# A change to a kernel

A Trainium2 kernel in Tile. Each change is traced through the code before it is run; then its result is given, and at the end why.

## The inputs

From the reference program:

~~~python
D_MODEL = 1024
BATCH = 1
SEQ = 512
DEPTH = 2
GRID_W = 64
CTX_LEN = 256
HEAD_DIM = 64
A_HEADS = 8
A_KV_HEADS = 2
A_WINDOW = 128
A_BLOCK = 128
B_HEADS = 8
NA_ROWS = 8
NA_COLS = 16
QA_W = A_HEADS * HEAD_DIM
KVA_W = A_KV_HEADS * HEAD_DIM
QKVB_W = B_HEADS * HEAD_DIM
EVEN_SPLITS = (QA_W, QA_W + KVA_W, QA_W + 2 * KVA_W, QA_W + 2 * KVA_W + QKVB_W, QA_W + 2 * KVA_W + 2 * QKVB_W)
EVEN_IN = QA_W + 2 * KVA_W + 3 * QKVB_W
EVEN_OUT = (A_HEADS + B_HEADS) * HEAD_DIM
C_HEADS = 16
C_Q_RANK = 384
C_KV_RANK = 256
C_NOPE = 64
C_ROPE = 32
C_V = 64
C_IN = C_Q_RANK + C_KV_RANK + C_ROPE
C_OUT = C_HEADS * C_V
Q_BLOCK = 128
D_FF = 4 * D_MODEL
N_EVEN = (DEPTH + 1) // 2
N_ODD = DEPTH // 2
ROPE_THETA = 10000.0
NORM_EPS = 1e-6
NEG_INF = -1e30
kernel_name = 'hybrid_prefix_dit_block'
~~~

The reference program's inputs, by name, type and shape:

~~~text
x: float32 [1, 512, 1024]
c: float32 [1, 1024]
ctx: float32 [1, 256, 1024]
c_ctx: float32 [1024]
ada_w: float32 [2, 1024, 6144]
ada_b: float32 [2, 6144]
norm_mix: float32 [2, 1024]
norm_mlp: float32 [2, 1024]
mlp_w1: float32 [2, 1024, 4096]
mlp_w2: float32 [2, 4096, 1024]
e_w_in: float32 [1, 1024, 2304]
e_w_out: float32 [1, 1024, 1024]
a_q_norm: float32 [1, 64]
a_k_norm: float32 [1, 64]
a_sink: float32 [1, 8]
b_q_norm: float32 [1, 64]
b_k_norm: float32 [1, 64]
b_rpb: float32 [1, 8, 15, 31]
o_w_in: float32 [1, 1024, 672]
o_qa_norm: float32 [1, 384]
o_kva_norm: float32 [1, 256]
o_w_uq: float32 [1, 384, 1536]
o_w_ukv: float32 [1, 256, 2048]
o_qn_nope: float32 [1, 64]
o_qn_rope: float32 [1, 32]
o_kn_nope: float32 [1, 64]
o_kn_rope: float32 [1, 32]
o_w_out: float32 [1, 1024, 1024]
~~~

## The kernel

This version passes the check below. Parts that the changes do not touch are left out, as marked.

~~~python
from collections import defaultdict
from contextlib import ExitStack
import numpy as np
import concourse.bass as bass
import concourse.tile as tile
from concourse import mybir
from concourse._compat import with_exitstack
F32 = mybir.dt.float32
F32R = mybir.dt.float32r
BF16 = mybir.dt.bfloat16
AF = mybir.ActivationFunctionType
ALU = mybir.AluOpType
# ... lines 13 to 15 left out
NT = NL + NCX
# ... lines 17 to 156 left out
class Side:
    def __init__(self, clock, g):
        self.clock, self.g = clock, g
        self.wants = next(g, None)
    def step(self, force=False):
        if self.wants is None:
            return False
        est = begins(self.clock, self.wants)
        if not force and (est is None or est > self.clock.t["pe"] + 0.1):
            return False
        self.wants = next(self.g, None)
        return True
    def finish(self):
        while self.step(True):
            pass
# ... lines 172 to 227 left out
):
    nc = tc.nc
    ctx.enter_context(tc.manual_schedule())
    ck = Clock()
    pe, act, dve, pool = (Engine(e, n, ck) for e, n in (
        (nc.tensor, "pe"), (nc.scalar, "act"), (nc.vector, "dve"), (nc.gpsimd, "pool")))
    sp = Engine(nc.sync, "sp", ck)
# ... lines 235 to 241 left out
    def area(tag):
        return big if tag in ("A", "B", "x") else late
    def ring(p, tag, n, shape, dtype=F32):
        return Ring(ck, p, [f"{tag}{i}" for i in range(n)], shape, dtype)
    def banks(*ids):
        return Ring(ck, pp, [f"b{i}" for i in ids], [128, 512])
# ... lines 248 to 254 left out
    sqs, qgs = lazy("sq", 2, [128, NT]), lazy("qg", 5, [128, NT])
# ... lines 256 to 291 left out
    class Weights:
# ... lines 293 to 307 left out
        def pump(self, force=False, eng=None):
            while self.loaded and self.his.ready() is not None and (
                    force or ck.done(self.loaded[0][0]) <= ck.t["pe"]):
# ... lines 311 to 330 left out
    def pick(n, psum):
        a = ck.t["act"] + 0.19 + n / 1200
        d = ck.t["dve"] + 0.07 + n / (960 if psum else 1920)
# ... lines 334 to 340 left out
    def pick2(n):
        d = ck.t["dve"] + 0.07 + n / 960
        p = ck.t["pool"] + 0.3 + 2.3 * n / 1000
# ... lines 344 to 438 left out
    def ada_stream(bank, mring, rows_, parts):
        steps = [(layer, j, e, k) for layer, j in parts for e in range(2) for k in range(8)]
        W.spare = 1
        yield [lambda: len(W.raws.free) > 0]
        nxt = ada_load(W.raws, *steps[0])
        ps = None
        for i, (layer, j, e, k) in enumerate(steps):
            raw = nxt
            yield [raw] + ([bank] if ps is None else [])
            if ps is None:
                ps = bank.get(f"ada_ps{layer}{j}")
            ada_mm(ps, e, k, raw)
            W.raws.put(raw)
            if i + 1 < len(steps):
                nxt = ada_load(W.raws, *steps[i + 1])
            if k == 7 and e == 1:
                yield [rows_]
                yield from ada_finish(ps, mring, rows_, layer, j)
                bank.put(ps)
                ps = None
        W.spare = 0
        W.load()
# ... lines 461 to 498 left out
    class Fold:
# ... lines 500 to 522 left out
        def stat(self):
# ... lines 524 to 531 left out
            self.r = qgs().get(f"fr_{self.name}")
# ... lines 533 to 539 left out
        def free(self):
            qgs().put(self.r)
# ... lines 542 to 614 left out
    def values(halves, M, O, P, PT, RB, sums):
        for hf in halves:
# ... lines 617 to 620 left out
            def pv(ci):
# ... lines 622 to 626 left out
                PT.put(pts.pop(ci))
            for ci in range(nch):
                kn, v, b0, nb, cs = hf.chunks[ci]
                w = nb * 128
                yield [M, PT] + hf.p
# ... lines 632 to 636 left out
                pts[ci] = PT.get(f"pt_{hf.name}{ci}")
# ... lines 638 to 669 left out
    def gemms(jobs, M):
        for job in jobs:
            yield [job.ready]
            yield from job.gemm(M)
            job.done = True
    def preps(jobs, M):
        for job in jobs:
# ... lines 677 to 679 left out
    def finishes(jobs, M):
        for job in jobs:
# ... lines 682 to 733 left out
    def square(dst, src):
        n = src.free_size()
        if ck.t["act"] + 0.19 + n / 1200 < ck.t["pool"] + 0.3 + 2.3 * n / 1000:
# ... lines 737 to 749 left out
    def mixer0(hh, hl, ap, oT):
        S, O, M, A = banks(0, 1, 2), banks(3), banks(4, 5, 6), banks(7)
        P = ring(ap, "P", 3, [128, 2, 648])
        PT = ring(ap, "PT", 3, [128, 512])
# ... lines 754 to 771 left out
        jobs, halves, named, finished = [], [], {}, []
# ... lines 773 to 936 left out
        jobs.append(kva)
        jobs += [Unit(u, [("q", 2, r_qa, None, 0)] * 2) for u in ("qa01", "qa23")]
# ... lines 939 to 982 left out
        def na_pair(i):
# ... lines 984 to 986 left out
            class KQ(Unit):
# ... lines 988 to 995 left out
                def prep(self, M):
                    if i == 0:
                        BT.free.append((ck.used(tab), "z1"))
                    yield [lambda: "toep" in box, BT]
                    box["b"] = BT.get(f"bt{i}")
                    for h in range(2):
                        bt = box["b"][:, h]
                        th = box["toep"][:, h * 480:h * 480 + 256].rearrange("p (r k j) -> p k r j", r=8, k=4)
                        for o0, k0, kn in ((0, 0, 4), (256, 1, 3), (448, 0, 3)):
                            v4 = lambda t: t[:, o0:o0 + kn * 64].rearrange("p (k r j) -> p k r j", k=kn, r=8)
                            pool.tensor_tensor(v4(bt), th[:, k0:k0 + kn], v4(nmask), op=ALU.add)
                    TO.put(box["toep"])
                    yield from super().prep(M)
            jobs.append(KQ(kn_, [("k", 3, None, g_kb, 8), ("q", 2, None, g_qb, 4)]))
            jobs.append(V(i, box))
            kk = lambda h: (named[kn_, 0][h], named[kn_, 0][2])
            q = lambda: named[kn_, 1]
            def cemit(blocks):
                def emit(h, c):
                    for b, n in enumerate(blocks):
                        qk(c[:, b, :], h, q(), n * 128, *kk(h), NL, NCX)
                return emit
            def local(f):
                def emit(h, s):
                    o, loc = 0, []
                    for b in range(2):
                        n = 2 * f + b
                        w = nkey[n]
                        qk(s[:, o:o + w], h, q(), n * 128, *kk(h), key0[n], w)
                        loc.append((s[:, o:o + w], b, w, box["b"][:, h, boff[n]:boff[n] + w]))
                        o += w
                    return loc
                return emit
            vs = lambda c, kn: LazyV(lambda h: box["v"][0:kn, c, 64 * h:64 * h + 64])
            ready = lambda: (kn_, 1) in named
            ctxc = [(128, vs(5 + c, 128), 0, 2, [c * 128] * 2) for c in range(2)]
            for f in range(2):
                ns = (2 * f, 2 * f + 1)
                chunks = list(ctxc)
                for c, (c0, kn) in enumerate(((0, 64), (64, 128), (192, 128), (320, 128), (448, 64))):
                    bl = [n for n in ns if key0[n] <= c0 and c0 + kn <= key0[n] + nkey[n]]
                    if bl:
                        chunks.append((kn, vs(c, kn), bl[0] - ns[0], len(bl), [256 + c0 - key0[n] for n in bl]))
                def dst(o, r, f=f):
                    d = oT[:, 4 + i, 0:NL].rearrange("p (r c j) -> p c r j", r=8, c=4)
                    v = lambda t: t.rearrange("p (c r j) -> p c r j", c=2, r=8)
                    dve.tensor_tensor(d[:, 2 * f:2 * f + 2], v(o), v(r), op=ALU.mult)
                def sdone(f=f):
                    if f == 1:
                        BT.put(box["b"])
                halves.append(Half(f"b{i}{f}", cemit(ns), [local(f)], chunks, dst, ready, sdone))
                halves[-1].vready = lambda: vn_ in named
            def dstc(o, r):
                dve.tensor_tensor(oT[:, 4 + i, NL:NT], o, r, op=ALU.mult)
            def sdonec():
                for ti in range(2):
                    for t in named[kn_, ti]:
                        QK.put(t)
            def vdonec():
                VF.put(box["v"])
                finished.append(4 + i)
            halves.append(Half(f"bc{i}", cemit((4, 5)), [], ctxc, dstc, ready, sdonec, vdonec))
            halves[-1].vready = lambda: vn_ in named
        for i in range(4):
            window_pair(i)
        for i in range(4):
            na_pair(i)
        wt = [W.take(f"kva_{j}") for j in range(2)]
        w = kva.weights(wt)
        six = banks(0, 1, 2, 3, 4, 5)
        ps = [six.get(f"g_kva{b}", [128, 256]) for b in range(6)]
        for k in range(8):
            for b in range(6):
                mm3t(ps[b], ha(k, b), w(k), k == 0, k == 7)
            if k == 3:
                W.release(wt[0])
        W.release(wt[1])
        for b in range(3):
            kva.evac(b, [ps[2 * b], ps[2 * b + 1]])
        dve.tensor_copy(wmask_b, wm)
        SQ.put(wm)
# ... lines 1077 to 1083 stand in the diff
            yield [lambda: bool(lateP), M.need(4)]
            for r in (S, S, S, O):
                slot = min(M.free)
                M.free.remove(slot)
                r.free.append(slot)
        lr = big.tile([128, 2, 3072], F32R, tag="A", name="lr")
        kb = big.tile([128, 8, NT], F32R, tag="B", name="kb")
        zt = late.tile([128, 4096], F32, tag="oT1", name="zt")
        zq = zt[:, 0:1536].rearrange("p (k t) -> p k t", k=3)
        zkv = zt[:, 1536:3072].rearrange("p (k t) -> p k t", k=2)
        rope = zt[:, 3072:4096].rearrange("p (a t) -> p a t", a=2)
        act.dma_start(rope[64:96], rope96_in)
        tab = late.tile([128, 640], F32, tag="rope", name="ropeq")
        act.dma_start(tab, ropeq_in)
        qcos, qsin = tab[:, 0:128].rearrange("p (b d) -> p b d", b=4), tab[:, 128:].rearrange("p (x d) -> p x d", d=32)
        cq = tuple(lr[:, s, 0:1536].rearrange("p (k t) -> p k t", k=3) for s in range(2))
        ckv = tuple(lr[:, s, 1536:3072].rearrange("p (k t) -> p k t", k=2) for s in range(2))
        named, jobs, fins, halves, lateP = {}, [], [], [], {}
        sq_, qg_ = sqs(), qgs()
        R = slice(64, 96)
        a3 = (fold.hh, fold.hl)
        class Low(Wide):
            def __init__(self, name, k, nk, z, dst, gcol, rank, segs, sh):
                super().__init__(name, a3, segs)
                self.k, self.nk, self.z, self.dst, self.gcol, self.rank, self.sh = k, nk, z, dst, gcol, rank, sh
            def begin(self):
                yield [qg_]
                self.t, self.b = qg_.get(f"lt_{self.name}"), []
            def evac(self, ps, seg):
                fold.evac(ps, seg, self.t, self.b)
                z = self.z[:, self.k]
                for si, t0, n, o in seg[2]:
                    act.activation(z[:, t0:t0 + n], self.t[:, t0:t0 + n], AF.Identity, bias=self.b[0][:, si:si + 1])
            def finish(self, M):
                T = self.dst[0].shape[2]
                z = self.z[:, self.k]
                qg_.put(self.t)
                yield [sq_]
                sq = sq_.get(f"lsq_{self.name}")
                act.activation(sq[:, 0:T], z, AF.Square)
                if self.k == 0:
                    self.sh["acc"] = sq
                    return
                acc = self.sh["acc"]
                dve.tensor_tensor(acc[:, 0:T], acc[:, 0:T], sq[:, 0:T], op=ALU.add)
                sq_.put(sq)
                if self.k < self.nk - 1:
                    return
                yield [acc, M]
                st = M.get(f"lst_{self.name}", [128, 16])
                stats(st, acc, 0, 1, T // 128)
                sq_.put(acc)
                box = []
                yield from rsq([(st[:, 0:T // 128], 0, 1.0 / self.rank)], T // 128, self.name, box)
                M.put(st)
                for t0, n in SEG[:1 + (T == NT)]:
                    yield [box[0], M]
                    r = M.get(f"lr_{self.name}{t0}")
                    spread(r, box[0], t0, n)
                    for k in range(self.nk):
                        z = self.z[:, k, t0:t0 + n]
                        dve.scalar_tensor_tensor(z, z, gains_sb[:, self.gcol + k:self.gcol + k + 1], r[:, 0:n],
                                                 op0=ALU.mult, op1=ALU.mult)
                        split(self.dst[0][:, k, t0:t0 + n], self.dst[1][:, k, t0:t0 + n], z)
                    M.put(r)
                named[self.name] = True
        class Rot(Wide):
            def __init__(self):
                super().__init__("oi5", a3, fold.segs())
            def begin(self):
                yield [qg_]
                self.t, self.b = qg_.get("kr_t"), []
            def evac(self, ps, seg):
                fold.evac(ps, seg, self.t, self.b)
                for si, t0, n, o in seg[2]:
                    act.activation(self.t[R, t0:t0 + n], self.t[R, t0:t0 + n], AF.Identity,
                                   bias=self.b[0][R, si:si + 1])
            def gemm(self, M):
                yield from super().gemm(M)
                fold.free()
# ... lines 1164 to 1204 left out
        for k in range(2):
            jobs.append(Low(f"oi{3 + k}", k, 2, zkv, ckv, 10, 256, fold.segs(), {} if k == 0 else jobs[0].sh))
        lat_segs = [(256, 258, [(0, 256, 256, 0)], 256), (0, 256, [(0, 0, 256, 0)], None)]
        for k in range(3):
            jobs.append(Low(f"oi{k}", k, 3, zq, cq, 7, 384, lat_segs, {} if k == 0 else jobs[2].sh))
        fins += jobs
# ... lines 1211 to 1213 left out
        def mlapool():
# ... lines 1215 to 1219 left out
            lateP["PT"] = Slots([pc[:, 6 * NT + j * 512:6 * NT + (j + 1) * 512] for j in range(3)])
# ... lines 1221 to 1237 left out
        P, PT, Q = (SlotView(k) for k in ("P", "PT", "Q"))
# ... lines 1239 to 1377 left out
        for i in range(0, 8, 2):
# ... lines 1379 to 1381 left out
            jobs += trio
# ... lines 1383 to 1422 left out
        jobs[0].first(M, fold)
        weave(ck, [hand_over(), values(halves, M, O, P, PT, RB, SU), scores(halves, S, P, SU, 0, turn),
                   scores(halves, S, P, SU, 1, turn), finishes(fins, M), preps(jobs, M), gemms(jobs[1:], M)])
# ... lines 1426 to 1445 left out
    def mlp(M, layer, fold, xt, g, tags, side, nxt):
        T = fold.T
        segs = SEG[:1 + (T == NT)]
        def along():
            if side is not None:
                side.step()
        nf = None
        for c in range(4):
            uh = area(tags[0]).tile([128, 8, T], F32R, tag=tags[0], name=f"uh{layer}{c}")
            ul = area(tags[1]).tile([128, 8, T], F32R, tag=tags[1], name=f"ul{layer}{c}")
            for f in range(8):
# ... lines 1457 to 1474 left out
                r = qgs().get(f"r_{name}")
# ... lines 1476 to 1482 left out
                qgs().put(r)
# ... lines 1484 to 1488 left out
            for ms in ((0, 1), (2,), (3,), (4,), (5,), (6,), (7,)):
                wts = [W.take(f"w2_{layer}_{c}_{m}") for m in ms]
                if c == 3 and ms[0] == 0 and nxt is not None:
                    side.finish()
# ... lines 1493 to 1496 left out
                        for ps, (t0, n) in zip(pss[m], segs):
                            for k in ks:
                                mm3(ps[:, 0:n], tile8(wt)(k), cols((uh, ul), t0, n)(k), k == 0, k == 7)
                for wt in wts:
                    W.release(wt)
                for m in ms:
                    for si, (t0, n) in enumerate(segs):
                        add_res(xt, m, pss[m][si], g, t0, n, si)
                        M.put(pss[m][si])
                    if c == 3:
                        if nxt is None:
                            sp.dma_start(out[m * 128:(m + 1) * 128, :], xt[:, m, 0:NL])
                        else:
                            nf.put(m)
                    along()
        return nf
    hh = big.tile([128, 8, NT], F32R, tag="A", name="hh_a0")
    hl = big.tile([128, 8, NT], F32R, tag="B", name="hl_a0")
    allb = banks(0, 1, 2, 3, 4, 5, 6)
    with tc.tile_pool(name="az", bufs=1) as az:
        azr = Ring(ck, az, [f"az{i}" for i in range(16)], [128, 1024])
        azq = Ring(ck, az, [f"aq{i}" for i in range(3)], [128, NT])
        raws = [[ada_load(azr, 0, 0, e, k) for k in range(8)] for e in range(2)]
        W.load()
        silu()
        prepare_constants()
        acc = azq.get("nacc_a0")
        for k in range(8):
            sq = acc if k == 0 else azq.get(f"nsq_a0{k}")
            act.activation(sq, x_sb[:, k, :], AF.Square)
            if k:
                dve.tensor_tensor(acc, acc, sq, op=ALU.add)
                azq.put(sq)
        st = allb.get("nst_a0", [128, 16])
        stats(st, acc, 0, 1, 6)
        azq.put(acc)
        box = []
        run(rsq([(st[:, 0:6], 0, 1.0 / 1024)], 6, "a0", box))
        allb.put(st)
        rs = []
        for t0, n in SEG:
            r = allb.get(f"nr_a0{t0}")
            spread(r, box[0], t0, n)
            rs.append(r)
        for k in range(8):
            for r, (t0, n) in zip(rs, SEG):
                dve.tensor_tensor(x_sb[:, k, t0:t0 + n], x_sb[:, k, t0:t0 + n], r[:, 0:n], op=ALU.mult)
        for r in rs:
            allb.put(r)
        aps = allb.get("ada_ps00")
        for e in range(2):
            for k in range(8):
                ada_mm(aps, e, k, raws[e][k])
        run(ada_finish(aps, allb, azq, 0, 0))
        allb.put(aps)
        a, b = coefs(0, 0)
        for _ in range(2):
            W.pump(True, pool)
        for k in range(9):
            if k:
                dve.tensor_tensor(hl[:, k - 1, :], x_sb[:, k - 1, :], hh[:, k - 1, :].bitcast(F32), op=ALU.subtract)
            if k == 8:
                break
            for si, (t0, n) in enumerate(SEG):
                dve.tensor_scalar(x_sb[:, k, t0:t0 + n], x_sb[:, k, t0:t0 + n], a[:, k, si:si + 1], b[:, k, si:si + 1],
                                  op0=ALU.mult, op1=ALU.add)
            act.activation(hh[:, k, :], x_sb[:, k, :], AF.Copy)
    oT = big.tile([128, 8, NT], F32, tag="x", name="oT")
    ORDER = list(range(8))
    with tc.tile_pool(name="at0", bufs=1) as ap0:
        mixer0(hh, hl, ap0, oT)
    late = ctx.enter_context(tc.tile_pool(name="late", bufs=1))
    oh = big.tile([128, 8, NT], F32R, tag="A", name="oh0")
    ol = big.tile([128, 8, NT], F32R, tag="B", name="ol0")
    for k in ORDER:
        split(oh[:, k, :], ol[:, k, :], oT[:, k, :])
    x1 = big.tile([128, 8, NT], F32, tag="x", name="x1")
    for k in range(0, 8, 2):
        sp.dma_start(x1[:, k:k + 2, 0:NL], xv[:, k:k + 2])
        sp.dma_start(x1[:, k:k + 2, NL:NT], cv[:, k:k + 2])
# ... lines 1577 to 1583 stand in the diff
    oh1 = big.tile([128, 8, NL], F32R, tag="A", name="oh1")
    ol1 = late.tile([128, 8, NL], F32R, tag="C", name="ol1")
    for k in range(8):
        split(oh1[:, k, :], ol1[:, k, :], oT1[:, k, :])
    M = banks(0, 1, 2, 3, 4, 5, 6, 7)
    fold = Fold(M, x1, NL, coefs(1, 1), ("B", "D"), "m1")
    out_proj(M, (oh1, ol1), x1, gate(1, 0), SEG[:1], "oo", fold, list(range(8)))
    mlp(M, 1, fold, x1, gate(1, 1), ("A", "oT1"), None, None)
def _constants():
    f = np.float32
    ident = np.eye(128, dtype=f)
    perm = np.zeros((128, 32), f)
    for m in range(32):
        perm[64 + (m ^ 8), m] = 1
    t = np.arange(NL)
    row, col = t // 64, t % 64
    def table(dim):
        half = dim // 4
        inv = (f(10000.0) ** (-np.arange(half, dtype=f) / f(half))).astype(f)
        c, s = np.zeros((dim, NL), f), np.zeros((dim, NL), f)
        for p, pos in enumerate((row, col)):
            ang = pos.astype(f)[None, :] * inv[:, None]
            b = p * 2 * half
            c[b:b + half] = np.cos(ang)
            c[b + half:b + 2 * half] = np.cos(ang)
            s[b:b + half] = -np.sin(ang)
            s[b + half:b + 2 * half] = np.sin(ang)
        return np.stack([c, s], 1)
    def tokens(tab):
        return tab.reshape(tab.shape[0], 2, 4, 128).transpose(3, 1, 2, 0)
    t64, t32 = tokens(table(64)), tokens(table(32))
    rope = np.concatenate([t64[:, 0].reshape(128, 256), np.repeat(t64[:, 1][:, :, None], 4, 2).reshape(128, 1024)], 1)
    ropeq = np.concatenate([t32[:, 0].reshape(128, 128), np.repeat(t32[:, 1][:, :, None], 4, 2).reshape(128, 512)], 1)
    neg = f(-1e30)
    i, j = np.arange(128)[:, None], np.arange(128)[None, :]
    wmask = np.stack([np.where(j >= i, f(0), neg), np.where(j <= i, f(0), neg)], 1).astype(f)
    def nm(cb, k0, kn):
        m = np.zeros((8, 16, kn, 8, 8), f)
        for qi in range(16):
            c = 16 * cb + qi
            c0 = min(max(c - 8, 0), 48)
            for kg in range(kn):
                for kj in range(8):
                    kc = 8 * (k0 + kg) + kj
                    if not c0 <= kc < c0 + 16:
                        m[:, qi, kg, :, kj] = neg
        return m.reshape(128, kn * 64)
    nmask = np.concatenate([nm(1, 1, 4), nm(0, 0, 3), nm(3, 5, 3)], 1)
    return {"ident_in": ident, "perm_in": perm, "rope_in": rope, "ropeq_in": ropeq, "rope96_in": table(32),
            "wmask_in": wmask, "nmask_in": nmask}
def _tiles(w, c=128):
    k, n = w.shape
    return w.reshape(k // 128, 128, n // c, c).transpose(2, 1, 0, 3)
def _layout(i):
    def pad(v):
        return np.concatenate([v, np.zeros(128 - v.shape[0], v.dtype)])
    d = {}
    d["xT"] = i["x"][0].T
    d["ctxT"] = i["ctx"][0].T
    d["cc"] = np.stack([i["c"][0].reshape(8, 128).T, i["c_ctx"].reshape(8, 128).T], 2)
    d["ada_w"] = i["ada_w"]
    d["ada_b"] = i["ada_b"].reshape(2, 48, 128).transpose(2, 0, 1)
    d["norms"] = np.stack([i["norm_mix"].reshape(2, 8, 128), i["norm_mlp"].reshape(2, 8, 128)], 0).transpose(3, 0, 1, 2)
    d["mlp_w1"] = np.stack([_tiles(w) for w in i["mlp_w1"]])
    d["mlp_w2"] = np.stack([np.stack([_tiles(w[c * 1024:(c + 1) * 1024]) for c in range(4)]) for w in i["mlp_w2"]])
    t = _tiles(i["e_w_in"][0])
    units = [(4, 5), (0, 1), (2, 3)] + [(10 + j, 6 + j) for j in range(4)]
    d["e_w_in"] = np.stack([np.concatenate([t[a], t[b]], 2).reshape(128, 2, 4, 256).transpose(1, 0, 2, 3)
                            for a, b in units])
    d["e_w_v"] = t[14:18]
    d["e_w_out"] = _tiles(i["e_w_out"][0])
    two = lambda v: np.concatenate([v, v])
    kr = i["o_kn_rope"][0]
    cols = [two(i["a_q_norm"][0]), two(i["a_k_norm"][0]), two(i["b_q_norm"][0]), two(i["b_k_norm"][0]),
            two(i["o_kn_nope"][0]), pad(np.concatenate([i["o_qn_nope"][0], i["o_qn_rope"][0]])),
            np.concatenate([kr, kr, kr, kr])]
    cols += list(i["o_qa_norm"][0].reshape(3, 128)) + list(i["o_kva_norm"][0].reshape(2, 128))
    d["gains"] = np.stack(cols, 1)
    row = lambda v: np.broadcast_to(v.reshape(1, -1), (128, v.size))
    d["rows"] = np.concatenate([row(i["a_q_norm"]), row(i["a_k_norm"]), row(i["o_qn_rope"]), row(i["a_sink"])], 1)
# ... lines 1664 to 1692 left out
~~~

## The check

Each version is built for the chip and then run in the instruction-level simulator with its race detector on. The run must end, and the outputs must be finite and agree with the reference within bounds. A version can fail by a data race, a semaphore race, a deadlock, NaN or inf, wrong values, a read of memory that it has not written, or a refusal by the build. The simulator fills memory that was never written with NaN and refuses most reads of bytes that still belong to an earlier tile. Tile gives a tile its slot at its first write; tiles of one tag take their slots in the order in which the code first writes them, while other ready work may be reordered; a deadlock over slots is found when the kernel is built.

## Change 1, to the kernel above

~~~diff
--- before.py
+++ after.py
@@ -1077,7 +1077,7 @@
         kva.done = True
         turn = [0]
         weave(ck, [values(halves, M, O, P, PT, RB, SU), scores(halves, S, P, SU, 0, turn), scores(halves, S, P, SU, 1, turn), finishes(jobs, M), preps(jobs, M),
-                   ada_stream(A, M, PT, [(0, 1), (0, 2)]), gemms(jobs[1:], M)])
+                   ada_stream(A, M, PT, [(0, 1), (0, 2), (1, 0)]), gemms(jobs[1:], M)])
     def mixer1(fold):
         S, O, M = banks(), banks(), banks(0, 1, 2, 3, 4, 5, 6, 7)
         def hand_over():
@@ -1577,7 +1577,7 @@
     M = banks(0, 1, 2, 3, 4, 5, 6)
     fold = Fold(M, x1, NT, coefs(0, 1), ("C", "D"), "m0")
     out_proj(M, (oh, ol), x1, gate(0, 0), SEG, "eo", fold, ORDER)
-    side = Side(ck, ada_stream(banks(7), M, qgs(), [(1, 0), (1, 1), (1, 2)]))
+    side = Side(ck, ada_stream(banks(7), M, qgs(), [(1, 1), (1, 2)]))
     fold = mlp(M, 0, fold, x1, gate(0, 1), ("A", "B"), side,
                lambda: Fold(M, x1, NT, coefs(1, 0), ("C", "D"), "a1"))
     oT1 = mixer1(fold)
~~~

### Trace

1. Hunk 1 changes the `parts` list of the `ada_stream` woven in `mixer0` from `[(0, 1), (0, 2)]` to `[(0, 1), (0, 2), (1, 0)]`. It touches bank 7 through `A`, the `W.raws` ring, and the rings `M` (banks 4, 5, 6) and `PT` (3 slots of [128, 512]) used by `ada_finish`. Hunk 2 removes `(1, 0)` from the side stream that runs beside `mlp` of layer 0, on bank 7, `M` (banks 0 to 6) and `qgs()`. No shape, tag or index expression changes.

2. Trip counts. `steps` holds 16 entries per part (2 values of e, 8 of k). The mixer0 stream goes from 32 to 48 steps, and the side stream from 48 to 32. The total stays 80, so each (layer, j, e, k) is still loaded once. Part (0, 0) is still done in the prologue by `ada_mm(aps, e, k, raws[e][k])`.

3. First trip in mixer0: i=0 is (0,1,0,0), and `ps = bank.get("ada_ps01")` takes bank 7. At i=15 (k=7, e=1) `ada_finish` runs, then `bank.put(ps)` and `ps = None`. At i=16 the bank is taken again as `ada_ps02`, and at i=32 as the new `ada_ps10`. Could bank 7 be in use by another ring then? In mixer0 `S` has 0 to 2, `O` 3, `M` 4 to 6 and `A` 7. `six` uses banks 0 to 5 before the weave. Bank 7 belongs to this stream alone.

4. Last trip: at i=47, `if i + 1 < len(steps)` is false, so no load is left pending. `W.raws.put(raw)` returns each raw, then `W.spare = 0` and `W.load()` follow. In the old list the same tail came at i=31. The raw held by the stream is one at a time: put at i, loaded again at once for i+1. Between i=31 and i=32 one raw is again held by the prefetch, as between i=15 and i=16 before.

5. Does longer holding of `W.spare = 1` starve the weight loader? The gemm jobs in mixer0 take weights while the stream is live. The stream needs `[raw]`, meaning a completed load, plus bank 7, and at the end of a part a slot of `PT` and what `ada_finish` asks of `M`. None of these waits on the stream's own end. The other generators compete for `PT` and `M` but give both back (`PT.put(pts.pop(ci))`, `M.put`). The interior of `weave`, `W.load` and `W.take` is left out, so the exact effect on issue order cannot be read; the same contention existed for two parts.

6. What if the stream outlasts the other generators? Then `weave` has only this one to advance; `M` and `PT` are free by then. `W.raws` holds the already prefetched raw. The loop therefore finishes before `mixer0` returns, and `at0` closes after that. The `PT` slots live in `ap0`; `rows_.get` and its return happen inside `ada_finish`, within that scope.

7. Where does the result of part (1, 0) go, and is that place alive in mixer0? The consumers are `coefs(1, 0)`, called in the lambda passed as `nxt`, and beyond it. The body of `ada_finish` is left out. It receives only `(ps, mring, rows_, layer, j)` and is called with layer 0 parts from mixer0 and layer 1 parts from the side stream, so its destination is indexed by (layer, j). `coefs(0, 1)` and `gate(0, 1)` are read after mixer0 closes, so results of this stream already outlive `at0`. Whether layer 1 shares a buffer with layer 0 cannot be seen. The old order wrote (1,0), (1,1) and (1,2) while `gate(0, 1)` was still being read by `add_res` in `mlp` of layer 0, so a shared buffer would already break the original; separate ones are indicated.

8. Does each j depend on another part? j indexes three thirds of the 6144 ada columns; `d["ada_b"]` is `reshape(2, 48, 128)`, 16 columns per j. j=0 gives shift and scale of the mix norm, part of j=1 the mix gate: `gate(1, 0)` is used after mixer1. Could `coefs(1, 0)` be read before it is written? It is now written in mixer0, earlier than before. In `mlp`, `side.finish()` at c == 3 still completes (1, 1) and (1, 2) before `nxt` is used, ahead of `gate(1, 0)` and `coefs(1, 1)`.

9. Side stream with two parts: the first yield needs `len(W.raws.free) > 0`, and `ada_load` starts at (1, 1, 0, 0). `along()` calls `side.step()` and returns False at the end when `wants` is None; `finish` loops until False. An early end runs `W.spare = 0` and `W.load()` sooner, which only lets the loader use one more slot. Bank 7 is put back before mixer1 opens `banks(0, ..., 7)`.

10. `rows_` shape: `PT` tiles are [128, 512] and `qgs` tiles [128, 768]. Does part (1, 0) need more than a `PT` tile? `ada_finish` for (0, 1) and (0, 2) uses `PT`, and for (0, 0) `azq`; each part spans 2048 columns alike, in one PSUM bank, 512 columns wide. A j == 0 branch needing a wider row would be in the left-out body; the printed call gives no sign of it.

11. Weighing: the move keeps every load, produces (1, 0) earlier, and leaves its consumers later. The riskiest new access is the third `bank.get` of bank 7 with its finish through `M` and `PT` under contention; `bank.put(ps)` after `ada_finish`, and bank 7 having no other user in mixer0, close it. Remaining doubt lies in slot waits inside the unseen loader and weave. The forecast is a pass.

Verdict before the run: it passes the check (chance of passing: 83 in 100).

### Result

The version passed the check.

## Why change 1 passed

A near version read memory that it had not written, or went out of bounds:

~~~text
RuntimeError: Attempt to read data for sbuf tensor mod1_105 (id: 22) accessed memory that's uninitialized
~~~

From that version to this one:

~~~diff
--- before.py
+++ after.py
@@ -1078,5 +1078,5 @@
         turn = [0]
         weave(ck, [values(halves, M, O, P, PT, RB, SU), scores(halves, S, P, SU, 0, turn), scores(halves, S, P, SU, 1, turn), finishes(jobs, M), preps(jobs, M),
-                   ada_stream(A, M, PT, [(0, 1), (0, 2)]), gemms(jobs[1:], M)])
+                   ada_stream(A, M, PT, [(0, 1), (0, 2), (1, 0)]), gemms(jobs[1:], M)])
     def mixer1(fold):
         S, O, M = banks(), banks(), banks(0, 1, 2, 3, 4, 5, 6, 7)
@@ -1578,5 +1578,5 @@
     fold = Fold(M, x1, NT, coefs(0, 1), ("C", "D"), "m0")
     out_proj(M, (oh, ol), x1, gate(0, 0), SEG, "eo", fold, ORDER)
-    side = Side(ck, ada_stream(banks(7), M, qgs(), [(1, 0)]))
+    side = Side(ck, ada_stream(banks(7), M, qgs(), [(1, 1), (1, 2)]))
     fold = mlp(M, 0, fold, x1, gate(0, 1), ("A", "B"), side,
                lambda: Fold(M, x1, NT, coefs(1, 0), ("C", "D"), "a1"))
~~~

Each modulation part `(layer, j)` must be computed before the first `coefs` or `gate` that reads it. That rule comes from the code. The prologue computes (0, 0) with `ada_mm(aps, e, k, raws[e][k])`; the changed `mixer0` list gives (0, 1), (0, 2), (1, 0), and the side list gives (1, 1), (1, 2). All six parts are present. The easiest break is in layer 1, whose readers are `coefs(1, 0)`, `gate(1, 0)`, `coefs(1, 1)` and `gate(1, 1)`. Part (1, 0) is done inside `mixer0`, since its stream is woven there, and `side.finish()` at `c == 3` drains the other two before `mixer1` starts; their printed readers, `gate(1, 0)`, `coefs(1, 1)` and `gate(1, 1)`, come after it.

The near version's side list was `[(1, 0)]` alone and its `mixer0` list ended at (0, 2), so nothing produced (1, 1) or (1, 2). Its message names `mod1_105` as read while uninitialized, which by its name is likely the layer 1 modulation tile. The message does not name the reader; it is likely one of the layer 1 gates or coefficients after `mlp`. The line `[(1, 1), (1, 2)]`, together with `(1, 0)` in `mixer0`, removes that gap. Bank 7 serves the third part because each part ends with `bank.put(ps)`.

On a chip. No chip run of this version is shown, and a pass in the simulator leaves that open.

The trace in hindsight. The forecast was right. Step 2 decided it, by accounting for every part: 16 steps each, 32 to 48 and 48 to 32, 80 in total; step 8 added the order against the readers. Step 9 has one slip that changes nothing: `along()` returns nothing, and it is `side.step()` that returns False when `wants` is None. The result settles the doubts of step 5 about the loader and of step 10 about the row width for this run, and the name `mod1_105` supports step 7's separate layer buffers. Steps 5, 7 and 10 rested on left-out lines, and so did step 3's claim that bank 7 has no other user and step 9's effect on the loader, as did step 8's assignment of columns to j and step 6's use of `rows_` inside `ada_finish`.

To carry over. When a change moves parts of a precomputed table between two streams, list every part against the streams that produce it and check that each is produced once, before its first reader.
